# A change to a kernel

A Trainium2 kernel in raw Bass. Each change is traced through the code before it is run; then its result is given, and at the end why.

## The inputs

From the reference program:

~~~python
D_MODEL = 1024
BATCH = 1
SEQ = 1024
DEPTH = 1
GRID_W = 64
CTX_LEN = 256
N_MOD = 6
EPS = 1e-6
RW_HEAD_DIM = 64
RW_HEADS = (D_MODEL // 2) // RW_HEAD_DIM
RW_WIDTH = RW_HEADS * RW_HEAD_DIM
RW_DECAY_LORA = 64
RW_AAA_LORA = 64
RW_GATE_LORA = 128
RW_GN_EPS = 1e-5 * RW_HEAD_DIM
CONV_K = 3
HG_KEY_DIM = 64
HG_VAL_DIM = 64
HG_HEADS = (D_MODEL // 2) // HG_VAL_DIM
HG_KWIDTH = HG_HEADS * HG_KEY_DIM
HG_VWIDTH = HG_HEADS * HG_VAL_DIM
HG_CHUNK = 32
D_MIX = RW_WIDTH + HG_VWIDTH
IN_SPLITS = (RW_WIDTH, RW_WIDTH, RW_WIDTH, 2 * RW_DECAY_LORA, 2 * RW_AAA_LORA, RW_GATE_LORA,
             HG_KWIDTH, HG_KWIDTH, HG_KWIDTH, HG_VWIDTH, HG_VWIDTH)
P_IN = sum(IN_SPLITS)
N_EXPERTS = 64
N_GROUPS = 8
TOPK_GROUPS = 4
TOP_K = 8
D_EXPERT = D_MODEL // 4
D_SHARED = D_MODEL // 4
ROUTE_SCALE = 2.5
MOE_BLOCK = 256
CONV_WIDTH = 4
MIX_WIDTH = 2 * D_MODEL
ATT_HEAD_DIM = 64
ATT_WIDTH = MIX_WIDTH // 4
ATT_HEADS = ATT_WIDTH // ATT_HEAD_DIM
Q_BLOCK = 128
SSD_HEAD_DIM = 64
def setup_inputs(seed=0):
    out = dict(first_inputs(seed))
    for name, value in second_inputs(seed + 1).items():
        if name != "x":
            out[name + "_2"] = value
    return out
def setup_inputs(seed=0):
    import zlib
    import numpy as np
    out = dict(_drawn_inputs(seed))
    spreads = {}
    factors = {'rw_lnx_g': 2.978,
     'rw_lnx_b': 5.606,
     'hg_norm_g': 2.914,
     'q_norm_g_2': 8.0,
     'k_norm_g_2': 8.0,
     'ssd_conv_b_2': 3.518,
     'lru_b_a_2': 63.082,
     'lru_b_x_2': 29.348}
    for name, (base, spread) in spreads.items():
        noise = np.random.default_rng([zlib.crc32(name.encode()), seed]).standard_normal(out[name].shape)
        drawn = base * np.exp(spread * noise) if base else spread * noise
        out[name] = jnp.asarray(drawn.astype(out[name].dtype))
    for name, factor in factors.items():
        out[name] = (out[name] * factor).astype(out[name].dtype)
    return out
~~~

## The kernel

This version passes the check below. Parts that the changes do not touch are left out, as marked.

~~~python
from contextlib import ExitStack
import concourse.bass as bass
from concourse import mybir
import numpy as np
F32 = mybir.dt.float32
F32R = mybir.dt.float32r
BF16 = mybir.dt.bfloat16
I32 = mybir.dt.int32
U32 = mybir.dt.uint32
ALU = mybir.AluOpType
ACT = mybir.ActivationFunctionType
AX = mybir.AxisListType
P = 128
BANK = 512
D = 1024
KD = D // P
SEQ = 1024
CTX = 256
TOK = CTX + SEQ
GRID_W = 64
GRID_H = SEQ // GRID_W
HEAD = 64
HEADS = 8
WID = HEADS * HEAD
# ... lines 25 to 29 left out
HG_CHUNK = 32
# ... lines 31 to 40 left out
N_EXPERTS = 64
# ... lines 42 to 73 left out
class Stage:
# ... lines 75 to 82 left out
    def sb(self, name, shape, dt=F32):
        return self.ctx.enter_context(self.nc.sbuf_tensor(f"{self.name}_{name}", shape, dt))
    def psum(self, name, shape):
        return self.ctx.enter_context(self.nc.psum_tensor(f"{self.name}_{name}", shape, F32))
# ... lines 87 to 98 left out
def constant_tiles(nc, ctx):
    def sb(name, shape):
        return ctx.enter_context(nc.sbuf_tensor(name, shape, F32))
    return {
        "ident": sb("ident", [P, P]),
# ... lines 104 to 128 left out
    for half in range(2):
        rows = slice(half * HEAD, (half + 1) * HEAD)
# ... lines 131 to 139 left out
        for half in range(2):
# ... lines 141 to 154 left out
def modulation(nc, consts, c, c_ctx, w_mod, b_mod, mods):
    GROUPS, APART, RING = 4, 32, 8
# ... lines 157 to 167 left out
        def rows(g, n=2):
# ... lines 169 to 214 left out
def project_first(nc, consts, x, cx, mods, norm_g, w, par, rw, hg):
    HALF = TOK // 2
    WIDE = HALF + GRID_W
# ... lines 218 to 220 left out
    PER = len(kinds)
# ... lines 222 to 234 left out
    with Stage(nc, "front") as st:
# ... lines 236 to 291 left out
        def at(s, kind, lag=0):
# ... lines 293 to 305 left out
        def around(n):
            out = []
            top, rows, first = (CTX, 6, 0) if n < QT else (0, 10, 1)
# ... lines 309 to 327 left out
        def _(sp):
# ... lines 329 to 362 left out
            def stores(s):
                for d, kind, lag in ((0, "k", 6), (1, "k", 7)):
                    n = at(s, kind, lag)
                    if n is not None:
# ... lines 367 to 369 left out
                        for name, slot in src:
                            sp.dma_start(rw[name][d, channels(n), tokens(n)], b(slot)).then_inc(fac_sent[d], 16)
                        sp.dma_start(rw["tot"][d, channels(n), n // QT * RC:(n // QT + 1) * RC], tot[:, d, :]).then_inc(fac_sent[d], 16)
# ... lines 373 to 382 left out
                if n is not None:
                    sp.wait_ge(v_made, n + 1)
                    sp.dma_start(rw["v"][channels(n), tokens(n)], b("vc")).then_inc(v_sent, 16)
                    here, there = latent(n)
                    sp.wait_ge(aux_act, 5 * n + 5)
                    sp.dma_start(rw["gate"][channels(n), there], b("gt")[:, here]).then_inc(gate_sent, 16)
                    sp.wait_ge(bonus_made, n + 1)
                    sp.dma_start(rw["bonus"][channels(n), there], b("bn")[:, here]).then_inc(bonus_sent, 16)
# ... lines 391 to 431 left out
        def _(pe):
# ... lines 433 to 447 left out
            def columns(s, c):
                if kinds[s % PER][0] in ("k", "r", "v"):
                    first, size = 0, WIDE // 2
                else:
                    first, size = offset(s // PER * QT), HALF // 2
# ... lines 453 to 521 left out
        def _(act):
            def high(s):
                act.wait_ge(w_ready[s % 2], 16 * (s // 2 + 1))
                nc.scalar.copy(w_high[:, s % 2], wt[:, s % 2]).then_inc(w_rounded, 1)
# ... lines 526 to 571 left out
            for s in range(N):
# ... lines 573 to 584 left out
                elif kind == "ad":
                    nc.scalar.copy(two(b("ad")), src).then_inc(evicted, 1)
                elif kind == "gd":
                    nc.scalar.activation(two(b("gd")), src, ACT.Sigmoid).then_inc(evicted, 1)
                elif kind in ("k", "r", "v"):
# ... lines 590 to 592 left out
                    nc.scalar.copy(two(raw[:, j, :]), wide).then_inc(evicted, 1)
# ... lines 594 to 645 left out
                elif kind == "fb":
# ... lines 647 to 653 left out
                    nc.scalar.copy(two(b("gt")), ready).then_inc(aux_act, 1)
# ... lines 655 to 837 left out
        self.at = {}
        for n in range(units):
            for name in steps_of(n):
                self.at[n, name] = len(self.at) + 1
    def wait(self, eng, sem, n, name):
        if n >= 0:
            eng.wait_ge(sem, self.at[n, name])
def rwkv_mix(nc, consts, rw, par, mix, next_loads):
    GROUPS = QT
    LAST = TILES - 1
    MASK_AFTER, MASK_FROM, MASK_LEVEL = 0, 1, 2
    LEVELS = 5
    OFFSET = 6
    A, R, B, K, V = 0, 1, 2, 0, 1
    with Stage(nc, "rwmix") as st:
        def each(name, shape):
            return [st.sb(f"{name}{u}", shape) for u in range(GROUPS)]
        src, kv = each("src", [P, 2, 3, 2, P]), each("kv", [P, 2, 2, 2, P])
        bk, uv = each("bk", [P, 2, 2, P]), each("uv", [P, 2, 2, P])
        at, bkT = each("at", [P, 4, HEAD]), each("bkT", [P, 4, HEAD])
        cc = each("cc", [P, 2, 2, 2, HEAD])
        T, TT, W = each("T", [P, 4, HEAD]), each("TT", [P, 2, 2, HEAD]), each("W", [P, 2, 2, HEAD])
        X = each("X", [P, 3, 4, HEAD])
        zed, rest = each("zed", [P, 2, 2, HEAD]), each("rest", [P, 2, HEAD])
        S, faded = each("S", [P, 2, 2, 2, HEAD]), each("faded", [P, 2, 2, HEAD])
        y2, sq = (each(n, [P, 2, 2, HEAD]) for n in ("y2", "sq"))
        yacc = each("yacc", [P, LAT_TILES // 2, 2 * P])
        yn, res = each("yn", [P, 2, P]), each("res", [P, 2 * P])
        stat = each("stat", [P, 4, 4])
        bg = each("bg", [P, 2, 2, 2 * P])
        tot = st.sb("tot", [P, GROUPS, 2, 2 * TILES])
        lnx, eps = st.sb("lnx", [P, 2, QT]), st.sb("eps", [P, 1])
        ps = [st.psum(f"ps{u}", [P, 2, BANK]) for u in range(GROUPS)]
        once, totals = st.sem("once"), st.sem("totals")
        loaded = [[st.sem(f"loaded{u}{z}") for z in range(2)] for u in range(GROUPS)]
        bg_loaded = [[st.sem(f"bg_loaded{u}{z}") for z in range(2)] for u in range(GROUPS)]
        stored = [st.sem(f"stored{u}") for u in range(GROUPS)]
        products, by_vector, by_scalar, by_pool = ([st.sem(f"{n}{u}") for u in range(GROUPS)]
                                                   for n in ("products", "by_vector", "by_scalar", "by_pool"))
        LOADS = 10
        def latent(n):
            return n >= CTX_TILES
        def second(n):
            return n >= CTX_TILES + LAT_TILES // 2
        def finishing(n):
            return second(n - 1)
        def slots(n):
            norm = ["mean", "square", "var", "root", "norm", "back", "res", "gate"] if finishing(n) else []
            if n == TILES:
                return norm
            out = ["turn", "lay", "rest0", "prod", "masked", "rest1", "t0"] + norm[0:1]
# ... lines 889 to 899 left out
        def dve_steps(n):
# ... lines 901 to 903 left out
            out = ["keys", "at", "bk", "cc"] + norm[0:1]
# ... lines 905 to 920 left out
        PE, DV, AC, PO = (Counts(TILES + 1, f) for f in (pe_steps, dve_steps, act_steps, pool_steps))
# ... lines 922 to 929 left out
        def freed(eng, n, u):
            if n >= 0:
                DV.wait(eng, by_vector[u], n, "y" if latent(n) else "st1")
# ... lines 933 to 939 left out
        def chunk_of(step, d):
            return step if d == 0 else 1 - step
        def problems(steps=(0, 1)):
            return [(s, d, chunk_of(s, d), h) for s in steps for h in range(2) for d in range(2)]
        def half(c):
            return slice(c * HEAD, (c + 1) * HEAD)
        def span(first, n):
            return slice(first, first + n)
        def mask(k):
            return consts["rw_mask"][:, k].rearrange("p (e h) t -> p e h t", h=2)
        def both_banks(b, first, n):
            return b[:, :, first:first + n * P]
        W_AT, T_AT, TT_AT = 0, P, 2 * P
        REST_AT, NEW_AT, STATE_AT, Y_AT = 0, HEAD, 3 * HEAD, 5 * HEAD
        def stacked_rows(tile, side, c):
            at = [2 * d + s for d in range(2) for s in range(2) if chunk_of(s, d) == c]
            return tile[half(side)].rearrange("p e s t -> p (e s) t")[:, slice(at[0], at[1] + 1, at[1] - at[0])]
        def turned_rows(b, bank, first, side):
            return b[half(side), bank, span(first, 2 * P)].rearrange("p (e t) -> p e t", e=2)
        def stacked(h):
            return slice(h * HEAD, (h + 1) * HEAD)
        def product_to(b, rows, h, d, c, other):
            first, last = 2 * other + d, 4 + 2 * c + d
            return b[rows, h, :].rearrange("p (k t) -> p k t", t=HEAD)[:, slice(first, last + 1, last - first), :]
        eye4 = over(consts["eye"][:, :], 4)
        @block.sync
        def _(sp):
            def load(n, u):
                z, rows = n % 2, slice(u * P, (u + 1) * P)
                PE.wait(sp, products[u], n - 2, "st1")
                for d in range(2):
                    a = tile_of(n, d)
                    tk = slice(a * P, (a + 1) * P)
                    sp.dma_start(src[u][:, z, :, d, :], rw["abrk"][d, 0:3, rows, tk].rearrange("j p t -> p j t"))\
                        .then_inc(loaded[u][z], 16)
                    for c in range(2):
                        tk = slice(a * P + c * HEAD, a * P + (c + 1) * HEAD)
                        sp.dma_start(kv[u][:, z, K, d, half(1 - c)], rw["k"][d, rows, tk]).then_inc(loaded[u][z], 16)
                        sp.dma_start(kv[u][:, z, V, d, half(1 - c)], rw["v"][rows, tk]).then_inc(loaded[u][z], 16)
            def load_gates(n, u):
                if second(n - 2):
                    PO.wait(sp, by_pool[u], n - 1, "gate")
                for d in range(2):
                    sp.dma_start(bg[u][:, n % 2, :, d * P:(d + 1) * P], rw["bg"][:, u * P:(u + 1) * P, latent_columns(n, d)]
                                 .rearrange("j p t -> p j t")).then_inc(bg_loaded[u][n % 2], 16)
            def store(n, u):
                PO.wait(sp, by_pool[u], n + 1, "gate")
                for d in range(2):
                    sp.dma_start(mix[u * P:(u + 1) * P, latent_columns(n, d)], res[u][:, d * P:(d + 1) * P]).then_inc(stored[u], 16)
            load(0, 0)
            for d in range(2):
                sp.dma_start(tot[:, :, d, :], rw["tot"][d].rearrange("(u p) c -> p u c", p=P)).then_inc(totals, 16)
# ... lines 992 to 1008 left out
        def _(pe):
            def body(n, p, u, b):
                z = n % 2
                x = src[u][:, z]
                def turned_inverse():
                    for e in range(2):
                        op = nc.tensor.transpose(b[:, 0, span(TT_AT + e * P, P)], T[u][:, 2 * e:2 * e + 2, :], consts["ident"][:, :])
                    return op
                if p == "turn":
                    pe.wait_ge(loaded[u][z], (n // 2 + 1) * (16 * LOADS))
                    freed(pe, n - 1, u)
                    for bank, first, rows in ((0, 0, x[:, B]), (0, 2 * P, kv[u][:, z, V]), (1, 0, kv[u][:, z, K])):
                        for d in range(2):
                            op = nc.tensor.transpose(b[:, bank, span(first + d * P, P)], rows[:, d], consts["ident"][:, :])
                    op.then_inc(products[u], 1)
                elif p == "prod":
                    AC.wait(pe, by_scalar[u], n, "lay")
                    DV.wait(pe, by_vector[u], n, "keys")
                    for c in range(2):
                        for d in range(2):
                            for h in range(2):
                                queries = x[half(h), A:R + 1, d, half(c)]
                                nc.tensor.matmul(product_to(b, half(c), h, d, c, 0), x[half(h), B, d, half(c)], queries,
                                                 start=True, stop=True)
                                op = nc.tensor.matmul(product_to(b, half(1 - c), h, d, c, 1), kv[u][half(h), z, K, d, half(1 - c)], queries,
                                                      start=True, stop=True)
                    op.then_inc(products[u], 1)
                elif p == "t0":
                    DV.wait(pe, by_vector[u], n, "cc")
                    PO.wait(pe, by_pool[u], n, "tt")
                    for e in range(2):
                        op = nc.tensor.transpose(b[:, 0, span(TT_AT + e * P, P)], TT[u][:, e], consts["ident"][:, :])
                    op.then_inc(products[u], 1)
                elif p[0] == "w":
                    l = int(p[1])
                    AC.wait(pe, by_scalar[u], n, "res" if l == 4 and finishing(n) else f"t{l - 1}")
# ... lines 1045 to 1047 left out
                    for e in range(2):
                        for h in range(2):
                            for c in range(2):
                                k = 2 * e + h
                                op = nc.tensor.matmul(b[half(h), c, span(W_AT + e * HEAD, HEAD)], X[u][half(c), l % 3, k, :],
                                                      T[u][half(c), k, :], start=True, stop=True)
                    op.then_inc(products[u], 1)
                elif p[0] == "t":
                    l = int(p[1])
                    DV.wait(pe, by_vector[u], n, f"w{l}")
                    if l > 1:
                        AC.wait(pe, by_scalar[u], n, f"tt{l}")
                    for e in range(2):
                        for c in range(2):
                            for h in range(2):
                                old, step = TT[u][half(h), e, c, :], W[u][half(h), c, e, :]
                                if l == LEVELS:
                                    old, step = step, old
                                op = nc.tensor.matmul(b[half(c), h, span(T_AT + e * HEAD, HEAD)], old, step, start=True, stop=True)
                    if l == 1:
                        for s, d, c, h in problems():
                            op = nc.tensor.matmul(b[half(c), 1 - c, span(2 * P + (2 * s + h) * HEAD, HEAD)], bkT[u][half(1 - c), 2 * d + h, :],
                                                  uv[u][half(1 - c), d, s, stacked(h)], start=True, stop=True)
                    op.then_inc(products[u], 1)
                elif p[:2] == "as":
                    s = int(p[2])
                    if s == 0:
                        AC.wait(pe, by_scalar[u], n, f"t{LEVELS}")
                    else:
                        DV.wait(pe, by_vector[u], n, "st0")
                    for s, d, c, h in problems((s,)):
                        op = nc.tensor.matmul(b[half(c), h, span(REST_AT, HEAD)], x[half(h), A, d, half(c)], S[u][half(h), z, s, d, :],
                                              start=True, stop=True)
                    op.then_inc(products[u], 1)
                elif p[:2] == "vn":
                    s = int(p[2])
                    DV.wait(pe, by_vector[u], n, f"as{s}")
                    for s, d, c, h in problems((s,)):
                        op = nc.tensor.matmul(b[half(c), 0, span(NEW_AT + h * HEAD, HEAD)], T[u][half(c), 2 * d + h, :],
                                              rest[u][half(c), h, :], start=True, stop=True)
                    op.then_inc(products[u], 1)
                elif p[:2] == "st":
                    s = int(p[2])
                    AC.wait(pe, by_scalar[u], n, f"vn{s}")
                    if s == 0 or n < LAST:
                        for s, d, c, h in problems((s,)):
                            op = nc.tensor.matmul(b[half(h), 1, span(STATE_AT + d * HEAD, HEAD)], bk[u][:, d, s, stacked(h)],
                                                  uv[u][:, d, s, stacked(h)], start=True, stop=True)
                    if s == 1 and latent(n):
                        opened = set()
                        for s, d, c, h in problems():
                            y = b[half(c), h, span(Y_AT + (d if second(n) else 1 - d) * HEAD, HEAD)]
# ... lines 1100 to 1102 left out
                        for s, d, c, h in problems():
                            y = b[half(c), h, span(Y_AT + (d if second(n) else 1 - d) * HEAD, HEAD)]
                            op = nc.tensor.matmul(y, x[half(h), R, d, half(c)], S[u][half(h), z, s, d, :], start=False, stop=True,
                                                  skip_group_check=True)
                    op.then_inc(products[u], 1)
                elif p == "back":
                    DV.wait(pe, by_vector[u], n, "norm")
                    if n < TILES:
                        DV.wait(pe, by_vector[u], n, "w3")
                        AC.wait(pe, by_scalar[u], n, "tt3")
                    for e in range(2):
                        op = nc.tensor.transpose(b[:, 0, span(TT_AT + e * P, P)], yn[u][:, e, :], consts["ident"][:, :])
                    op.then_inc(products[u], 1)
            interleaved(body)
        @block.scalar
        def _(act):
            def body(n, p, u, b):
                def to_inverse(at):
                    PE.wait(act, products[u], n, p)
                    return nc.scalar.copy(T[u][:].rearrange("p (e h) t -> p h e t", h=2),
                                          both_banks(b, at, 1).rearrange("p h (e t) -> p h e t", e=2))
                if p == "turn":
                    PE.wait(act, products[u], n, p)
                    for side in range(2):
                        op = nc.scalar.copy(stacked_rows(bk[u], side, side), turned_rows(b, 0, 0, side))
                    op.then_inc(by_scalar[u], 1)
                elif p == "lay":
                    for side in range(2):
                        op = nc.scalar.copy(stacked_rows(uv[u], side, 1 - side), turned_rows(b, 0, 2 * P, side))
                    op.then_inc(by_scalar[u], 1)
                elif p == "t0":
                    PE.wait(act, products[u], n, p)
                    nc.scalar.copy(T[u][:].rearrange("p k t -> p (k t)"), b[:, 0, span(TT_AT, 2 * P)]).then_inc(by_scalar[u], 1)
                elif p[0] == "w" and int(p[1]) > 1:
                    PE.wait(act, products[u], n, p)
                    nc.scalar.copy(TT[u][:].rearrange("p e c t -> p (e c t)"), b[:, 0, span(TT_AT, 2 * P)]).then_inc(by_scalar[u], 1)
                elif p[0] == "t":
                    if p == "t1":
                        PE.wait(act, products[u], n, p)
                        for c in range(2):
                            nc.scalar.copy(zed[u][half(c)].rearrange("p s h t -> p (s h t)"), b[half(c), 1 - c, span(2 * P, 2 * P)])
                    to_inverse(T_AT).then_inc(by_scalar[u], 1)
                elif p[:2] == "vn":
                    s = int(p[2])
                    PE.wait(act, products[u], n, p)
                    for d in range(2):
                        rows = half(chunk_of(s, d))
                        op = nc.scalar.copy(uv[u][rows, d, s, :], b[rows, 0, span(NEW_AT, P)])
                    op.then_inc(by_scalar[u], 1)
                elif p == "square":
                    DV.wait(act, by_vector[u], n, "mean")
                    nc.scalar.activation(sq[u][:], y2[u][:], ACT.Square).then_inc(by_scalar[u], 1)
                elif p == "root":
                    DV.wait(act, by_vector[u], n, "var")
                    nc.scalar.activation(stat[u][:, 2, :], stat[u][:, 1, :], ACT.Sqrt, bias=eps[:, 0:1], scale=1.0 / HEAD)\
                        .then_inc(by_scalar[u], 1)
                elif p == "res":
# ... lines 1160 to 1163 left out
                    nc.scalar.activation(res[u][:, :], b[:, 0, span(TT_AT, 2 * P)], ACT.Identity, bias=lnx[:, 1, u:u + 1],
                                         scale=lnx[:, 0, u:u + 1]).then_inc(by_scalar[u], 1)
            interleaved(body)
        @block.vector
        def _(dve):
# ... lines 1169 to 1171 left out
            def body(n, p, u, b):
                z = n % 2
                def heads(ap):
                    return ap.rearrange("p h e v -> p (h e) v")
                def product(k):
                    return b[:, :, span(k * P, P)].rearrange("p h (e t) -> p h e t", e=2)
                def strict(out, other):
                    nc.vector.tensor_tensor(out[u][:].rearrange("p (e h) t -> p h e t", h=2), product(other),
                                            mask(MASK_AFTER).rearrange("p e h t -> p h e t"), ALU.mult).then_inc(by_vector[u], 1)
                if p == "turn":
                    PE.wait(dve, products[u], n, p)
                    for side in range(2):
                        op = nc.vector.tensor_copy(stacked_rows(bk[u], side, 1 - side), turned_rows(b, 1, 0, side))
                    op.then_inc(by_vector[u], 1)
                elif p == "prod":
                    PE.wait(dve, products[u], n, p)
                    strict(at, 0)
                elif p == "masked":
                    strict(bkT, 1)
                    for c in range(2):
                        op = nc.vector.tensor_tensor(cc[u][:, c], product(2 + c),
                                                     mask(MASK_FROM).rearrange("p e h t -> p h e t"), ALU.mult)
                    op.then_inc(by_vector[u], 1)
                elif p[0] == "w":
                    PE.wait(dve, products[u], n, p)
                    if int(p[1]) > 1:
                        AC.wait(dve, by_scalar[u], n, f"tt{p[1]}")
                    nc.vector.tensor_tensor(W[u][:].rearrange("p c e t -> p c (e t)"), both_banks(b, W_AT, 1),
                                            eye4.rearrange("p (c e) t -> p c e t", c=2), ALU.add).then_inc(by_vector[u], 1)
                elif p[:2] == "as":
                    s = int(p[2])
                    PE.wait(dve, products[u], n, p)
                    nc.vector.tensor_tensor(rest[u][:], b[:, :, span(REST_AT, HEAD)], zed[u][:, s], ALU.add).then_inc(by_vector[u], 1)
                elif p[:2] == "st":
                    s = int(p[2])
                    PE.wait(dve, products[u], n, p)
                    if s == 0 or n < LAST:
                        PO.wait(dve, by_pool[u], n, f"faded{s}")
                        to = S[u][:, z, 1] if s == 0 else S[u][:, 1 - z, 0]
                        for d in range(2):
                            a = 2 * tile_of(n, d) + chunk_of(s, d)
                            op = nc.vector.scalar_tensor_tensor(to[:, d, :], b[:, 1, span(STATE_AT + d * HEAD, HEAD)], tot[:, u, d, a:a + 1],
                                                                faded[u][:, s, d, :], ALU.mult, ALU.add)
                        op.then_inc(by_vector[u], 1)
                    if s == 1 and second(n):
                        nc.vector.tensor_tensor(y2[u][:], both_banks(b, Y_AT, 1).rearrange("p h (e t) -> p h e t", e=2),
                                                yacc[u][:, LAST - n].rearrange("p (h e t) -> p h e t", h=2, e=2), ALU.add)\
                            .then_inc(by_vector[u], 1)
                    elif s == 1 and latent(n):
                        nc.vector.tensor_copy(yacc[u][:, n - CTX_TILES].rearrange("p (h y) -> p h y", h=2), both_banks(b, Y_AT, 1))\
                            .then_inc(by_vector[u], 1)
                elif p == "mean":
# ... lines 1224 to 1226 left out
                    nc.vector.scalar_tensor_tensor(heads(y2[u][:]), last_of(stat[u][:, 0, :], HEAD), -1.0 / HEAD, heads(y2[u][:]),
                                                   ALU.mult, ALU.add).then_inc(by_vector[u], 1)
                elif p == "var":
                    AC.wait(dve, by_scalar[u], n, "square")
                    nc.vector.tensor_reduce(stat[u][:, 1, :], heads(sq[u][:]), AX.X, ALU.add).then_inc(by_vector[u], 1)
                elif p == "norm":
                    AC.wait(dve, by_scalar[u], n, "root")
                    nc.vector.reciprocal(stat[u][:, 3, :], stat[u][:, 2, :])
                    dve.drain()
                    nc.vector.tensor_tensor(yn[u][:].rearrange("p e (h v) -> p h e v", h=2), y2[u][:],
                                            stat[u][:, 3, :].rearrange("p (h e o) -> p h e o", h=2, o=1).broadcast_to([P, 2, 2, HEAD]),
                                            ALU.mult).then_inc(by_vector[u], 1)
            interleaved(body)
        @block.gpsimd
        def _(pool):
            def body(n, p, u, b):
# ... lines 1243 to 1250 left out
                if p == "prod":
                    DV.wait(pool, by_vector[u], n, "at")
# ... lines 1253 to 1264 left out
                elif p[:2] == "as":
                    s = int(p[2])
                    if s == 0:
                        DV.wait(pool, by_vector[u], n - 1, "st1")
                    else:
                        DV.wait(pool, by_vector[u], n, "st0")
                    if s == 0 or n < LAST:
                        pool.wait_ge(totals, 32)
                        for d in range(2):
                            a = 2 * tile_of(n, d) + chunk_of(s, d)
# ... lines 1275 to 1277 left out
                elif p == "gate":
                    AC.wait(pool, by_scalar[u], n, "res")
# ... lines 1280 to 1285 left out
class HgFirst:
    def __init__(self, nc, ctx):
        def sb(name, shape):
            return ctx.enter_context(nc.sbuf_tensor("hgfirst_" + name, shape, F32))
        def sem(name):
            return ctx.enter_context(nc.semaphore("hgfirst_" + name))
# ... lines 1292 to 1295 left out
        self.loaded = [[sem(f"loaded{d}{u}") for u in range(2)] for d in range(2)]
    def load(self, sp, hg, norm_g):
        for d in range(2):
            sp.dma_start(self.kh[:, d], hg["kh"][d, :, 0:CTX].rearrange("(j p) t -> p j t", p=P)).then_inc(self.loaded[d][0], 16)
# ... lines 1300 to 1305 left out
def hgrn_mix(nc, consts, begun, hg, mix):
    NC = P // HG_CHUNK
# ... lines 1308 to 1325 left out
    with Stage(nc, "hgmix") as st:
        src = [st.sb(f"src{d}", [P, 2, 4, QT, 2 * P]) for d in range(2)]
        tot, ii, ng = begun.tot, begun.ii, begun.ng
        g = st.sb("g", [P, QT, SEQ])
        rows = st.sb("rows", [P, TILES, WID])
# ... lines 1331 to 1336 left out
        kv = st.psum("kv", [P, NC, BANK])
# ... lines 1338 to 1341 left out
        once, i_loaded, loaded = begun.once, begun.i_loaded, begun.loaded
        st.sems.extend([once] + i_loaded + loaded[0] + loaded[1])
# ... lines 1344 to 1347 left out
        def half(h):
            return slice(h * HEAD, (h + 1) * HEAD)
# ... lines 1350 to 1361 left out
        def _(sp):
            def factors(r2, d):
                first = min(tile_of(4 * r2 + d), tile_of(4 * r2 + 2 + d)) * P
                tk = slice(first, first + 2 * P)
                for k, name in enumerate(("kh", "qs", "ks", "qc")):
                    sp.dma_start(src[d][:, r2 % 2, k], hg[name][d, :, tk].rearrange("(j p) t -> p j t", p=P))\
                        .then_inc(loaded[d][r2 % 2], 16)
# ... lines 1369 to 1383 left out
        def _(pe):
            def turn(e):
# ... lines 1386 to 1389 left out
                else:
                    r2, d = n // 4, n % 2
                    pe.wait_ge(loaded[d][r2 % 2], 16 if r2 == 0 else 64 * ((r2 + 1) // 2) + (16 if r2 % 2 == 0 else 0))
# ... lines 1393 to 1396 left out
                    op = nc.tensor.transpose(turns[:, j * P:(j + 1) * P], cols[:, j, :], consts["ident"][:, :])
# ... lines 1398 to 1407 left out
            def contributions(n):
# ... lines 1409 to 1412 left out
                for j in range(QT):
                    for w in range(NC):
                        tk = slice(w * HG_CHUNK, (w + 1) * HG_CHUNK)
# ... lines 1416 to 1466 left out
        def _(act):
            act.wait_ge(eps_made, 1)
            def output(n):
                if FIRST <= n < SECOND:
                    act.wait_ge(o_ready, n - FIRST + 1)
                    nc.scalar.copy(yacc[:, :, latent(n)], cells(po[:, :])).then_inc(o_copied, 1)
# ... lines 1473 to 1478 left out
            for k, (kind, n) in enumerate(events):
# ... lines 1480 to 1484 left out
                if kind == "i":
                    nc.scalar.copy(rows[:, n, :], turns[:, :]).then_inc(turns_read, 1)
                elif kind == "kh":
                    nc.scalar.copy(kht[:, n % 2, :], turns[:, :]).then_inc(turns_read, 1)
# ... lines 1489 to 1541 left out
def linear_tokens(nc, name, act, w, resid, out):
    K = w.shape[0]
# ... lines 1544 to 1547 left out
    with Stage(nc, name) as st:
# ... lines 1549 to 1591 left out
        def _(act_e):
            def factor(q):
# ... lines 1594 to 1596 left out
                nc.scalar.copy(a_high[:, q % 3], a[:]).then_inc(a_rounded, 1)
            factor(0)
            for k in range(KT):
                act_e.wait_ge(w_loaded[k % STEPS], 16 * (k // STEPS + 1))
                nc.scalar.copy(w_high[:, k], raw[:, k % STEPS, :]).then_inc(w_rounded, 1)
# ... lines 1602 to 1643 left out
def output_route(nc, consts, mix, w, resid, mods, norm_g, router_w, router_b, yn, sh_w, tb, table, total):
# ... lines 1645 to 1648 left out
    with Stage(nc, "out1") as st:
        w_high, w_low = (st.sb(n, [P, KD, D], F32R) for n in ("w_high", "w_low"))
        raw, rows, h2, wgu = tb["raw"], tb["rows"], tb["h2"], tb["sh_wgu"]
# ... lines 1652 to 1656 left out
        rw = st.sb("rw", [P, KD, N_EXPERTS])
# ... lines 1658 to 1663 left out
        before, base = st.sb("before", [P, P]), st.sb("base", [P, N_EXPERTS])
# ... lines 1665 to 1684 left out
        def _(sp):
# ... lines 1686 to 1710 left out
            sp.dma_start(rw[:], router_w.rearrange("(k p) e -> p k e", p=P)).then_inc(router_loaded, 16)
# ... lines 1712 to 1820 left out
        def _(act):
            def factor(q):
# ... lines 1823 to 1825 left out
                nc.scalar.copy(a_high[:, q % 2], a[:]).then_inc(a_rounded, 1)
# ... lines 1827 to 1835 left out
            def turns(i):
                act.wait_ge(turned, i + 1)
                nc.scalar.copy(h2[:, :, i * P:(i + 1) * P], pt[:].rearrange("p b (k t) -> p (b k) t", k=4)).then_inc(h2_made, 1)
# ... lines 1839 to 1844 left out
            for k in range(KD):
                act.wait_ge(w_loaded[k % STEPS], 16 * (k // STEPS + 1))
                nc.scalar.copy(w_high[:, k], raw[:, k % STEPS, :]).then_inc(w_rounded, 1)
# ... lines 1848 to 1971 left out
EXPERTS_AHEAD = 4
# ... lines 1973 to 1981 left out
def shared_expert(nc, consts, total, wdn, exp_w, gain, yn, tb, table):
# ... lines 1983 to 1986 left out
    with Stage(nc, "shared") as st:
# ... lines 1988 to 1993 left out
        nb, end, start, one = (st.sb(n, [P, NE]) for n in ("nb", "end", "start", "one"))
# ... lines 1995 to 1997 left out
        row = st.sb("row", [P, SPOTS], U32)
# ... lines 1999 to 2002 left out
        loaded, gu_ready, sg_ready, hid_ready, y_ready, y_used = (
            st.sem(n) for n in ("loaded", "gu_ready", "sg_ready", "hid_ready", "y_ready", "y_used"))
# ... lines 2005 to 2015 left out
        def _(sp):
            def expert(e):
                if e:
                    sp.sem_inc(tb["loaded"][e], 16)
                for j in range(2):
                    sp.dma_start(tb["exp_wgu"][:, e, :, j, :], exp_w[j][e].rearrange("(k p) m -> p k m", p=P)).then_inc(tb["loaded"][e], 16)
            sp.dma_start(wd[:], wdn.rearrange("(k p) m -> p k m", p=P)).then_inc(loaded, 16)
# ... lines 2023 to 2050 left out
        def _(pe):
# ... lines 2052 to 2062 left out
            pe.wait_ge(loaded, 16)
# ... lines 2064 to 2066 left out
                op = nc.tensor.transpose(own_row[:, j * P:(j + 1) * P], own[:, 0, j:j + 1], consts["ident"][:, :])
            op.then_inc(turned, 1)
            for c in range(DOWN):
# ... lines 2070 to 2076 left out
                if c == DOWN // 4:
                    pe.wait_ge(fetched, FETCHED)
                    nc.tensor.transpose(place_rows, places[:, :], consts["ident"][:, :]).then_inc(places_turned, 1)
# ... lines 2080 to 2150 left out
def routed_experts(nc, consts, yn, tb, routed, gain, total):
# ... lines 2152 to 2159 left out
    R = 4
    assert MT == 2 and STEP * BS % R == 0
    with Stage(nc, "routed") as st:
# ... lines 2163 to 2178 left out
        loaded = tb["loaded"]
        st.sems.extend(loaded)
# ... lines 2181 to 2211 left out
        def _(sp):
            def first(e, w):
                for j in range(2):
                    sp.dma_start(tb["exp_wgu"][:, w, :, j, :], routed[j][bass.ds(e, 1)].rearrange("o (k p) m -> p (o k) m", p=P))\
                        .then_inc(loaded[w], 16)
# ... lines 2217 to 2319 left out
                    op = nc.tensor.transpose(p_h[:, k * P:(k + 1) * P], hid[:, k * P:(k + 1) * P], consts["ident"][:, :])
# ... lines 2321 to 2324 left out
        def _(act):
            def rows(j, b):
# ... lines 2327 to 2329 left out
                nc.scalar.copy(x[:, b % 2].rearrange("p k t -> p (k t)"), p_x[:].rearrange("p b n -> p (b n)")).then_inc(x_made, 1)
            def up_owner(j):
                e, last = owner(act, j, 1), owner(act, j, SPOTS - 1)
                for w in range(WS):
                    act.wait_ge(loaded[w], (last + (WS - w)) // WS * 32 + (16 if w else 0))
                return e
            def up_copy(e, j, b, c):
                g = up_step(j, c)
                if not isinstance(j, int) or g >= R:
                    act.wait_ge(chunk_done, g - (R - 1))
# ... lines 2340 to 2342 left out
            def down_copies(j, b):
# ... lines 2344 to 2347 left out
                for m in range(MT):
                    act.wait_ge(chunk_done, down_step(j, m) - (R - 1))
# ... lines 2350 to 2357 left out
            def body(j, b, r):
# ... lines 2359 to 2373 left out
                nc.scalar.copy(hT[:].rearrange("p m t -> p (m t)"), p_h[:, 0:MT * P]).then_inc(hT_made, 1)
# ... lines 2375 to 2377 left out
        def _(dve):
# ... lines 2379 to 2385 left out
            def up_copies(es, j, b, c):
                g = up_step(j, c)
                if c == 0:
                    for w in range(WS):
                        dve.wait_ge(loaded[w], (es[-1] + (WS - w)) // WS * 32 + (16 if w else 0))
                if not isinstance(j, int) or g >= R:
                    dve.wait_ge(chunk_done, g - (R - 1))
# ... lines 2393 to 2396 left out
            def down_copies(j, b):
# ... lines 2398 to 2400 left out
                for m in range(MT):
                    dve.wait_ge(chunk_done, down_step(j, m) - (R - 1))
# ... lines 2403 to 2446 left out
def first_block(nc, consts, i, s):
    mods, mix = s["mods"], s["mix"]
    rw, hg = s["rw"], s["hg"]
# ... lines 2450 to 2462 left out
def moe_block(nc, consts, i, s):
    mods = s["mods"]
    gain = mods[0:1, 5 * D:6 * D]
    with ExitStack() as ctx:
        def sb(name, shape, dt=F32):
            return ctx.enter_context(nc.sbuf_tensor("moe_" + name, shape, dt))
        tb = {"slots": sb("slots", [P, QUADS + 4, 2]), "owner": sb("owner", [1, SPOTS * OWNERS], I32),
              "done": sb("done", [1, N_EXPERTS], I32), "counts": sb("counts", [P, N_EXPERTS]), "tok": sb("tok", [P, LAT_TILES]),
              "to": sb("to", [P, LAT_TILES * TOP_K], U32),
              "sent": [ctx.enter_context(nc.semaphore(f"rows_sent{u}")) for u in range(IN_FLIGHT)],
              "placed": ctx.enter_context(nc.semaphore("rows_placed")), "xg": sb("xg", [P, 2, D + N_EXPERTS]),
              "idx": [sb(f"idx{b}", [P, 1], U32) for b in range(4)], "idx_made": ctx.enter_context(nc.semaphore("idx_made")),
              "scattered": [ctx.enter_context(nc.semaphore(f"scattered{u}")) for u in range(2)],
              "gathered": [ctx.enter_context(nc.semaphore(f"gathered{u}")) for u in range(2)]}
# ... lines 2477 to 2484 left out
        tb["loaded"] = [ctx.enter_context(nc.semaphore(f"exp_loaded{w}")) for w in range(EXPERTS_AHEAD)]
# ... lines 2486 to 2511 left out
def attention(nc, consts, proj, at, mix, next_loads):
# ... lines 2513 to 2523 left out
    with Stage(nc, "attn") as st:
# ... lines 2525 to 2532 left out
        after = st.sb("after", [P, P])
# ... lines 2534 to 2593 left out
                    op = nc.tensor.transpose(large[:, i % 2, t * P:(t + 1) * P], vf[i][:, t * P:(t + 1) * P], consts["ident"][:, :])
# ... lines 2595 to 2639 left out
        def _(act):
            for i in range(QT):
                act.wait_ge(v_turned, i + 1)
                nc.scalar.copy(v[:, i].rearrange("p t c -> p (t c)"), large[:, i % 2, :]).then_inc(v_made, 1)
# ... lines 2644 to 2663 left out
            nc.vector.tensor_copy(ident_b[:, :], consts["ident"][:, :])
# ... lines 2665 to 2700 left out
class SsdFirst:
    def __init__(self, nc, ctx):
        def sb(name, shape):
            return ctx.enter_context(nc.sbuf_tensor("ssd_" + name, shape, F32))
        XT = SSD_WIDTH // P
        self.row, self.bc = sb("row0", [P, SSD_HEADS, 2 * P]), sb("bc0", [P, 2, SSD_GROUPS, 2 * P])
# ... lines 2707 to 2709 left out
        self.rows_loaded, self.x_loaded, self.z_loaded, self.da_loaded, self.small = (
            ctx.enter_context(nc.semaphore("ssd_" + n)) for n in ("rows_loaded0", "x_loaded0", "z_loaded0", "da_loaded", "small"))
# ... lines 2712 to 2734 left out
def ssd_mix(nc, consts, first, proj, sd, mix):
    XT, G, HG = SSD_WIDTH // P, SSD_GROUPS, SSD_HEADS // SSD_GROUPS
    N = SSD_CHUNKS
    with Stage(nc, "ssd") as st:
        xf, zf, bc, row = ([t, st.sb(n, t.shape)] for n, t in (("xf1", first.xf), ("zf1", first.zf), ("bc1", first.bc), ("row1", first.row)))
# ... lines 2740 to 2751 left out
        px, py, pst = (st.psum(n, [P, 2, BANK]) for n in ("px", "py", "pst"))
# ... lines 2753 to 2800 left out
        def _(pe):
            ident = consts["ident"]
# ... lines 2803 to 2927 left out
                op = nc.vector.tensor_scalar(skip[:, j, :], consts["ident"][:, :], dskip[:, j:j + 1], None, ALU.mult)
# ... lines 2929 to 2984 left out
def project_second(nc, consts, total, last_g, h, norm_g, w, par, proj, at, sd, mix):
# ... lines 2986 to 3000 left out
    with Stage(nc, "pre") as st:
# ... lines 3002 to 3045 left out
        sq_made, sums, guarded, qk_rooted, qk_made, qk_rounded, qk_split = (
            st.sem(n) for n in ("sq_made", "sums", "guarded", "qk_rooted", "qk_made", "qk_rounded", "qk_split"))
# ... lines 3048 to 3056 left out
        def at_step(s, kind, lag=0):
# ... lines 3058 to 3169 left out
        def _(pool):
# ... lines 3171 to 3173 left out
            def pair(t):
# ... lines 3175 to 3203 left out
                        op = nc.tensor.matmul(ps[:, a, BANK:2 * BANK], consts["ident"][:, :], parts_t[t % 2][j][:, a * BANK:(a + 1) * BANK],
                                              start=(j == 0), stop=(j == SPOTS - 2))
# ... lines 3206 to 3213 left out
                    nc.tensor.transpose(ps[:, 1, 0:ROWS], prow[:, :], consts["ident"][0:ROWS, 0:ROWS]).then_inc(cols_turned, 1)
# ... lines 3215 to 3224 left out
                    op = nc.tensor.transpose(aux[:, t % 2, k * P:(k + 1) * P], yb[:, t % 2, k * P:(k + 1) * P], consts["ident"][:, :])
# ... lines 3226 to 3480 left out
def second_block(nc, consts, i, s, out):
# ... lines 3482 to 3488 left out
    with ExitStack() as ctx:
        first = SsdFirst(nc, ctx)
# ... lines 3491 to 3495 left out
def two_blocks(nc, i, out):
    def dram(name, shape):
        return nc.dram_tensor(name, shape, F32, kind="Internal").ap()
    rw = {"abrk": dram("rw_abrk", (2, 4, WID, TOK)), "bg": dram("rw_bg", (2, WID, SEQ))}
    for j, n in enumerate(("a", "r", "b", "k")):
        rw[n] = rw["abrk"][:, j]
# ... lines 3502 to 3518 left out
        consts = constant_tiles(nc, ctx)
# ... lines 3520 to 3544 left out
~~~

## The check

Each version is built for the chip and then run in the instruction-level simulator with its race detector on. The run must end, and the outputs must be finite and agree with the reference within bounds. A version can fail by a data race, a semaphore race, a deadlock, NaN or inf, wrong values, a read of memory that it has not written, or a refusal by the build. The simulator fills memory that was never written with NaN and refuses most reads of bytes that still belong to an earlier tile.

## Change 1, to the kernel above

~~~diff
--- before.py
+++ after.py
@@ -1066,7 +1066,7 @@
                                 op = nc.tensor.matmul(b[half(c), h, span(T_AT + e * HEAD, HEAD)], old, step, start=True, stop=True)
                     if l == 1:
                         for s, d, c, h in problems():
-                            op = nc.tensor.matmul(b[half(c), 1 - c, span(2 * P + (2 * s + h) * HEAD, HEAD)], bkT[u][half(1 - c), 2 * d + h, :],
+                            op = nc.tensor.matmul(b[half(c), 1, span(2 * P + (2 * s + h) * HEAD, HEAD)], bkT[u][half(1 - c), 2 * d + h, :],
                                                   uv[u][half(1 - c), d, s, stacked(h)], start=True, stop=True)
                     op.then_inc(products[u], 1)
                 elif p[:2] == "as":
@@ -1139,8 +1139,7 @@
                 elif p[0] == "t":
                     if p == "t1":
                         PE.wait(act, products[u], n, p)
-                        for c in range(2):
-                            nc.scalar.copy(zed[u][half(c)].rearrange("p s h t -> p (s h t)"), b[half(c), 1 - c, span(2 * P, 2 * P)])
+                        nc.scalar.copy(zed[u][:].rearrange("p s h t -> p (s h t)"), b[:, 1, span(2 * P, 2 * P)])
                     to_inverse(T_AT).then_inc(by_scalar[u], 1)
                 elif p[:2] == "vn":
                     s = int(p[2])
~~~

### Trace

1. Hunk 1, PE step "t1": the four-column-block product of `bkT` and `uv` moves from bank `1 - c` to bank 1, still on partitions `half(c)`, columns 256..511 of `ps{u}`. Hunk 2, scalar step "t1": two half-height copies from banks `1 - c` into `zed` become one copy of all 128 partitions from bank 1. No semaphore or count changes.

2. Coverage. `problems()` gives `(s, d, c, h)` with c = s for d = 0 and c = 1 - s for d = 1. At s = 0: (d0,c0), (d1,c1) for h 0 and 1; at s = 1: (d0,c1), (d1,c0). Each c therefore gets all four blocks `(2*s+h)*64`, that is 256, 320, 384 and 448, each 64 wide. Bank 1, columns 256..511, is complete on both halves. The new copy is [128, 256] from one bank into `zed` [128, 2, 2, 64], with the same layout per row as before. Shape and values close, and nothing unwritten is read.

3. Who else holds bank 1, columns 256..511? The "prod" step put slots 4..7 there, read by the vector engine into `cc`. PE "t0" has `DV.wait(pe, by_vector[u], n, "cc")`, ahead of t1. State columns 192..319 and Y columns 320..447 belong to the previous trip, and "turn" calls `freed(pe, n - 1, u)`. For n = 0 there is no predecessor. The later state and Y writes come in "st", several waits after scalar's t1. Data lifetime closes.

4. Bank 0, columns 256..511 hold the turned inverse. The old write to bank 0 on `half(1)` disappears, so nothing there gets worse. In scalar, `PE.wait(act, products[u], n, p)` still precedes the copy, and `to_inverse(T_AT).then_inc` follows it. PE "w2" waits for scalar "t1". Lines 1045-1047 are left out; what they issue at w2 is not visible, but the printed wait precedes them. No new engine-to-engine overlap appears: T already used both banks in this step.

5. Accumulate flags: every T and zed matmul has `start=True, stop=True`. Clearing bits in bank 1 breaks no open group, because each output is written once. Data remain. Closed.

6. Next, TensorE against itself. The PSUM page of the Trainium skill says that writes from different row tiles of one tiling mode into one bank and quadrant must not happen at the same time; they raise a collision or give wrong sums, and software must order them. Row tiles in "t1": T matmuls use `TT[u][half(h), ...]` or `W[u][half(h), ...]`, so K = 64 rows in row half h, and write `b[half(c), h, ...]`. Row half 0 goes to bank 0 and row half 1 to bank 1.

7. The zed matmuls use `bkT[u][half(1 - c), ...]`, row half 1 - c. Before, they wrote bank `1 - c`: row half 1 to bank 1 and row half 0 to bank 0, agreeing with T. After the change, c = 1 reads row half 0 and writes partitions 64..127 of bank 1.

8. The issue order by hand: the last T matmul is e = 1, c = 1, h = 1: row half 1, partitions 64..127, bank 1, columns 192..255. Then zed (s0,d0,c0,h0): row half 1, partitions 0..63, bank 1. Then zed (s0,d1,c1,h0): row half 0, partitions 64..127, bank 1, columns 256..319. The first and third share bank 1 and quadrants 2 and 3 and come from different row tiles.

9. Does anything separate them? Between the T loop and `if l == 1:` there is no wait, and the sole increment is on the last op. The TensorE page says that matmuls in different row groups run concurrently, starting about 4 ns apart; ordered completion does not prevent that overlap. Each streams 64 columns, so the overlap window is real. It recurs for every u and every n, from n = 0.

10. Is this pattern used elsewhere with nothing between? "w" writes bank c from row half c; "prod" and "as" write bank h from row half h. "vn" sends both row halves to bank 0, but row half c goes to partitions `half(c)`, separate quadrants, and `DV.wait(pe, by_vector[u], n, f"as{s}")` precedes it. Among the zed matmuls alone, c = 0 and c = 1 also land in different quadrants. Only T against zed c = 1 shares a quadrant.

11. Weighing: layout, lifetime, flags and cross-engine waits hold. The one fault is the unordered pair of TensorE writes from two row tiles in bank 1, partitions 64..127. The uncertainty is whether the check models row-tile overlap within one queue. The forecast is a PSUM bank conflict at the first t1.

Verdict before the run: it fails with a data race (chance of passing: 25 in 100).

### Result

The version failed with a data race.

~~~text
PsumBankConflict: PSUM bank conflict (core 0): PE WRITE(rwmix_ps0) and the earlier PE WRITE(rwmix_ps0) both use PSUM bank 1, partitions 64-95, and nothing orders them: the earlier instruction is PE instruction #3710 and engine PE is only synchronized with PE instructions through #3702. PSUM collision: two Tensor Engine matmuls from different row tiles (stationary operands at SBUF partitions 64 and 0, tiling mode 64x64) write the same PSUM bank quadrant (partitions 64-127 and 64-127) without ordering. The PE array runs different row tiles of one tiling mode concurrently; on trn2 this is NRT error 1004 (PSUM_COLLISION) at 4 or more fp32 columns per matmul and silently wrong sums at 1-2 columns.
Prior Instruction I-7908 :  PE Matmult out=[dt.float32@rwmix_ps0_set+66240:[[1024, 64], [1, 64]]] in=[dt.float32@rwmix_W0_set+16576:[[256, 64], [1, 64]], dt.float32@rwmix_TT0_set+16576:[[256, 64], [1, 64]]] start_tensor_calc=True stop_tensor_calc=True tile_size=(64, 64) tile_position=(64, 64) 
Current Instruction I-7910 :  PE Matmult out=[dt.float32@rwmix_ps0_set+66304:[[1024, 64], [1, 64]]] in=[dt.float32@rwmix_uv0_set+256:[[512, 64], [1, 64]], dt.float32@rwmix_bkT0_set+128:[[256, 64], [1, 64]]] start_tensor_calc=True stop_tensor_calc=True tile_size=(64, 64) tile_position=(0, 64) 
~~~

## Trying a fix

Step 8's pair: I-7908, the last T matmul from SBUF partition 64, and I-7910, the c = 1 zed product from partition 0, share bank 1, partitions 64-127. With both kept in bank 1, a repair needs a completed wait or an explicit drain between them; PE "t0" lies before such waits and already has its operands.

~~~diff
--- before.py
+++ after.py
@@ -1039,4 +1039,7 @@
                     for e in range(2):
                         op = nc.tensor.transpose(b[:, 0, span(TT_AT + e * P, P)], TT[u][:, e], consts["ident"][:, :])
+                    for s, d, c, h in problems():
+                        op = nc.tensor.matmul(b[half(c), 1, span(2 * P + (2 * s + h) * HEAD, HEAD)], bkT[u][half(1 - c), 2 * d + h, :],
+                                              uv[u][half(1 - c), d, s, stacked(h)], start=True, stop=True)
                     op.then_inc(products[u], 1)
                 elif p[0] == "w":
@@ -1065,8 +1068,4 @@
                                     old, step = step, old
                                 op = nc.tensor.matmul(b[half(c), h, span(T_AT + e * HEAD, HEAD)], old, step, start=True, stop=True)
-                    if l == 1:
-                        for s, d, c, h in problems():
-                            op = nc.tensor.matmul(b[half(c), 1, span(2 * P + (2 * s + h) * HEAD, HEAD)], bkT[u][half(1 - c), 2 * d + h, :],
-                                                  uv[u][half(1 - c), d, s, stacked(h)], start=True, stop=True)
                     op.then_inc(products[u], 1)
                 elif p[:2] == "as":
~~~

The "cc" wait orders the products after "prod", and "w1" waits for scalar "t0", which waits for the products. The "t0" transposes use bank 0. Columns 256..511 of bank 1 should survive until scalar "t1", since printed W and T writes end at column 255. Counts stay equal. The remaining risk is a conflicting access in left-out lines 1045-1047 or an unexpected tiling check, which seems small. Chance of passing: 90 in 100.

The patched version passed the check.

The run confirms that the zed products, issued in "t0", are ordered before the T matmuls and that their data survive until the copy; it was not run on a chip. The patch cures the fault and keeps bank 1 and the single copy. It gives up an early release: scalar "t0" needs the transposes alone, but now also waits for the eight products. The printed code shows no other place to mend.

## Why change 1 failed

The deciding rule is in the PSUM page of the Trainium skill: software must order writes from different row tiles of one tiling mode into one bank × quadrant. Queue order does not do that. Before the change, the index `1 - c` protected these lines by giving each row half the bank that the T loop gives it. A chip would be harmed: with 64 fp32 columns the page and the message give error 1004 (not run).

The trace in hindsight. The forecast was right, and by the true cause. Steps 6 to 9 decided it, and they hold: step 8 named the very pair that the message reports.

The last sentence of step 10 holds only for pairs from different row tiles: the T products with c = 0 and h = 1 also share bank 1, partitions 0-63, with the c = 0 zed products, but both come from row half 1. Step 4 touched the left-out lines at w2, but the verdict did not rest on them. Step 11 doubted whether the check models row tiles within one queue; the result settles that it does. The patched version shows that an earlier step, with waits between it and the T matmuls, makes bank 1 usable for both halves.

To carry over. When a matmul's output moves to another PSUM bank, list the row tile (start partition of the stationary operand) and the bank × quadrant of it and of each unordered neighbour on TensorE. Writes from two different row tiles of one tiling mode into one bank × quadrant need an ordering, even where their columns are disjoint.
